# A change to a kernel

A Trainium2 kernel in Tile for eight cores. Each change is traced through the code before it is run; then its result is given, and at the end why.

## The inputs

From the reference program:

~~~python
D_MODEL = 2048
BATCH = 1
SEQ = 512
DEPTH = 1
CONV_WIDTH = D_MODEL // 2
CONV_KERNEL = 31
SSM_WIDTH = D_MODEL // 2
SSM_GROUP = 16
SSM_GROUPS = SSM_WIDTH // SSM_GROUP
SSM_STATE = 64
N_BRANCHES = 2
IN_WIDTH = 2 * CONV_WIDTH + SSM_WIDTH + N_BRANCHES * D_MODEL
PEER_HEADS = 8
PEER_KEYS = 128
PEER_EXPERTS = PEER_KEYS * PEER_KEYS
PEER_QDIM = 256
PEER_HALF = PEER_QDIM // 2
PEER_TOPK = 16
PEER_TOKEN_BLOCK = 128
RMS_EPS = 1e-6
LN_EPS = 1e-5
DT_MIN = 1e-3
DT_MAX = 1e-1
kernel_name = "hybrid_conv_s5_peer_block"
~~~

The reference program's inputs, by name, type and shape, before any split over the cores:

~~~text
x: bfloat16 [1, 512, 2048]
norm_mix: bfloat16 [1, 2048]
w_in: bfloat16 [1, 2048, 7168]
b_gate: bfloat16 [1, 4096]
conv_w_dw: bfloat16 [1, 31, 1024]
conv_b_dw: bfloat16 [1, 1024]
conv_ln_g: bfloat16 [1, 1024]
conv_ln_b: bfloat16 [1, 1024]
conv_w_out: bfloat16 [1, 1024, 2048]
ssm_a_re: bfloat16 [1, 64, 64]
ssm_a_im: bfloat16 [1, 64, 64]
ssm_log_dt: bfloat16 [1, 64]
ssm_b_re: bfloat16 [1, 64, 64, 16]
ssm_b_im: bfloat16 [1, 64, 64, 16]
ssm_c_re: bfloat16 [1, 64, 16, 64]
ssm_c_im: bfloat16 [1, 64, 16, 64]
ssm_d: bfloat16 [1, 1024]
ssm_w_val: bfloat16 [1, 1024, 2048]
ssm_w_gate: bfloat16 [1, 1024, 2048]
w_out: bfloat16 [1, 2048, 2048]
norm_ffn: bfloat16 [1, 2048]
peer_w_q: bfloat16 [1, 2048, 2048]
peer_sub_keys: bfloat16 [1, 8, 2, 128, 128]
peer_u: bfloat16 [1, 16384, 2048]
peer_v: bfloat16 [1, 16384, 2048]
norm_final: bfloat16 [2048]
~~~

## The kernel

This version passes the check below. Parts that the changes do not touch are left out, as marked.

~~~python
import math
import concourse.bass as bass
import concourse.tile as tile
from concourse import mybir
F32 = mybir.dt.float32
BF = mybir.dt.bfloat16
I32 = mybir.dt.int32
ALU = mybir.AluOpType
ACTF = mybir.ActivationFunctionType
AX = mybir.AxisListType
ALL = ("core_a", "core_b", "hbm")
GROUPS = [list(range(8))]
def input_shard_spec():
    c2 = (None, None, ALL)
    c1 = (None, ALL)
    return {
        "conv_w_dw": c2,
        "conv_b_dw": c1,
        "conv_ln_g": c1,
        "conv_ln_b": c1,
        "conv_w_out": c2,
        "ssm_a_re": (None, ALL, None),
# ... lines 23 to 36 left out
def kernel(tc, ins, outs):
# ... lines 38 to 42 left out
    with st:
        big = st.enter_context(tc.tile_pool(name="big", bufs=1))
        cst = st.enter_context(tc.tile_pool(name="cst", bufs=1))
        wk = st.enter_context(tc.tile_pool(name="wk", bufs=1))
        ps = st.enter_context(tc.tile_pool(name="ps", bufs=1, space=bass.MemoryType.PSUM))
        def B(name, shape, dt, off):
            return big.tile(shape, dt, name=name, offset=off)
        def acc(dt=F32, shape=None):
            return ps.tile(shape or [128, 512], dt, name="acc", tag="acc", bufs=4)
        def sd(dt=F32, shape=None):
            return ps.tile(shape or [128, 512], dt, name="sd", tag="sd", bufs=2)
        def tpb(shape, dt=BF):
            return ps.tile(shape, dt, name="tpb", tag="tpb", bufs=2)
        def work(dt=F32, shape=None):
            return wk.tile(shape or [128, 512], dt, name="work", tag="work", bufs=6)
        def ag(o, i, pattern="R p f -> S p R f", rearr=False):
            with tc.collective(replica_groups=GROUPS, shared_outs=[o], sems=1) as cc:
                (recv,) = cc.sems
                kw = {"rearrange": pattern} if rearr else {"repeat": pattern}
                inc = cc.remote_dma_broadcast_einops(o, i, remote_sem=recv, **kw)
                cc.wait_inc(recv, inc, acquire=[o])
        ET = mybir.EngineType
        st.enter_context(tc.manual_schedule(engines={ET.PE, ET.DVE, ET.Activation}))
        V, S, T, G = nc.vector, nc.scalar, nc.tensor, nc.gpsimd
        dz = B("dz", [128, 512], BF, 18432)
        V.memset(dz[:], 0.0)
        identb = cst.tile([128, 128], BF, name="identb")
        identf = cst.tile([128, 128], F32, name="identf")
        onesf = cst.tile([128, 128], F32, name="onesf")
        G.memset(identf[:], 1.0)
        G.affine_select(out=identf[:], in_=identf[:], pattern=[[-1, 128]], compare_op=ALU.is_equal,
                        fill=0.0, base=0, channel_multiplier=1)
# ... lines 75 to 82 left out
        w_in_v = ins["w_in"][0].rearrange("(k p) n -> p k n", p=128)
        def load_x(dc):
            nc.sync.dma_start(out=x_sb[:, :, dc * 512:(dc + 1) * 512], in_=xv[:, :, dc * 512:(dc + 1) * 512])
        def load_w(o, n, b0, hh):
            nc.sync.dma_start(out=w_in[:, hh * 8:hh * 8 + 8, o:o + n],
                              in_=w_in_v[:, hh * 8:hh * 8 + 8, bass.ds(pid * n + b0, n)])
        a_raw = cst.tile([8, 2, 64], BF, name="a_raw")
        ldt = cst.tile([8, 1], BF, name="ldt")
# ... lines 91 to 93 left out
        braw = cst.tile([128, 2, 4, 16], BF, name="braw")
        for i, nm in enumerate(("ssm_b_re", "ssm_b_im")):
            nc.gpsimd.dma_start(out=braw[:, i], in_=ins[nm][0].rearrange("(P g) n h -> (g n) P h", g=2))
        vr1 = cst.tile([16, 128], BF, name="vr1")
# ... lines 98 to 106 left out
        vr = cst.tile([33, 128], BF, name="vr")
# ... lines 108 to 112 left out
        vr2 = cst.tile([6, 128], BF, name="vr2")
        gff = cst.tile([1, 256], BF, name="gff")
# ... lines 115 to 118 left out
        craw = cst.tile([128, 2, 64], BF, name="craw")
# ... lines 120 to 132 left out
        kraw = cst.tile([128, 2, 128], BF, name="kraw")
# ... lines 134 to 138 left out
        iok = cst.tile([128, 64], F32, name="iok")
        G.iota(iok[:], pattern=[[1, 64]], base=0, channel_multiplier=0, allow_small_or_imprecise_dtypes=True)
        glu = cst.tile([128, 544], BF, name="glu")
        G.memset(glu[:, 0:30], 0.0)
        npow = 9
        XB = B("XB", [128, 2, 8, 4, 32], BF, 0)
        XC = B("XC", [128, 2, npow, 4, 32], BF, 4096)
# ... lines 146 to 149 left out
        I4 = cst.tile([128, 32], BF, name="I4")
        for j in range(4):
            G.tensor_copy(I4[32 * j:32 * j + 32, :], identb[32 * j:32 * j + 32, 32 * j:32 * j + 32])
        wv = cst.tile([128, 8, 4], F32, name="wv")
# ... lines 154 to 157 left out
        def run(*chains):
            for i in range(max(len(c) for c in chains)):
                for c in chains:
                    if i < len(c):
                        c[i]()
        def rsqrt_steps(dst, src, n):
            hx = wk.tile([128, n], F32, name="hx", tag="hx", bufs=2)
            ti = wk.tile([128, n], I32, name="ti", tag="ti", bufs=2)
            yv = wk.tile([128, n], F32, name="yv", tag="yv", bufs=2)
# ... lines 167 to 178 left out
            ]
        def rsqrt(dst, src, n):
            run(rsqrt_steps(dst, src, n))
        pend = []
        def rep_fin():
            r, p = pend.pop(0)
            V.tensor_copy(r[:], p[:])
        def rep_dg(v4):
            dg = work()
            for tt in range(4):
                V.tensor_scalar(dg[:, tt * 128:(tt + 1) * 128], identf[:], v4[:, tt:tt + 1], None, op0=ALU.mult)
            return dg
        def rep_mm(dg, dst=None):
            p = sd()
            T.matmul(p[:], onesf[:], dg[:], start=True, stop=True)
            r = dst if dst is not None else work()
            pend.append((r, p))
            return r
        def rep_rows(v4, dst=None, fin=True):
            r = rep_mm(rep_dg(v4), dst)
            if fin:
                rep_fin()
            return r
        vec = cst.tile([128, 64], F32, name="vec")
# ... lines 203 to 206 left out
        ss = cst.tile([128, 4, 4], F32, name="ss")
        rs = cst.tile([128, 4], F32, name="rs")
        for a in range(4):
            G.tensor_copy(xo[:, :, a * 64:(a + 1) * 64], x_sb[:, :, bass.ds(pid * 64 + a * 512, 64)])
        rrep = cst.tile([128, 512], F32, name="rrep")
        DG = B("DG", [128, 8, 4, 32], BF, 151552)
        pa = acc()
        def x_T(dc):
            for k in range(dc * 4, dc * 4 + 4):
                tp = tpb([128, 512])
                for tt in range(4):
                    T.transpose(tp[:, tt * 128:(tt + 1) * 128], x_sb[:, tt, k * 128:(k + 1) * 128], identb[:])
                V.tensor_scalar(xgT[:, k, :], tp[:], vec[:, k:k + 1], None, op0=ALU.mult)
        def x_sq(dc):
            for tt in range(4):
                junk = wk.tile([128, 512], BF, name="junk", tag="junk", bufs=1)
                S.activation(junk[:], x_sb[:, tt, dc * 512:(dc + 1) * 512], ACTF.Square, accum_out=ss[:, tt, dc:dc + 1])
        def mm_in(p, o, k0, k1):
            for k in range(k0, k1):
                T.matmul(p[:], w_in[:, k, o:o + 128], xgT[:, k, :], start=(k == 0), stop=(k == 15))
        MAGIC = 12582912.0
        TWO_PI = 6.2831850
# ... lines 229 to 232 left out
        dt8 = cst.tile([8, 1], F32, name="dt8")
# ... lines 234 to 244 left out
        ldA = cst.tile([8, 4, 2, 64], F32, name="ldA")
# ... lines 246 to 253 left out
        mk = cst.tile([128, 4, npow], F32, name="mk")
        ang = B("ang", [128, 588], F32, 15872)
        rnd = B("rnd", [128, 588], F32, 73728)
        turn = cst.tile([128, 4], F32, name="turn")
        turn8 = cst.tile([128, 4], F32, name="turn8")
        t8r = cst.tile([128, 4], F32, name="t8r")
# ... lines 260 to 264 left out
        la = cst.tile([128, 4, 4], F32, name="la")
# ... lines 266 to 270 left out
        M_, A_, S_ = ALU.mult, ALU.add, ALU.subtract
        iok9 = iok[:, 0:npow].unsqueeze(1).broadcast_to([128, 4, npow])
        hs = cst.tile([128, 8, 4], F32, name="hs")
# ... lines 274 to 289 left out
        dg0 = rep_dg(rs)
        S.activation(mk[:], mk[:], ACTF.Exp)
        V.tensor_tensor(ang[:, 76:332].rearrange("p (a b) -> p a b", a=4), turn8[:].unsqueeze(2).broadcast_to([128, 4, 64]),
                        iok[:].unsqueeze(1).broadcast_to([128, 4, 64]), op=ALU.mult)
        mm_in(pa, 0, 12, 16)
        pg = acc()
        mm_in(pg, 128, 0, 16)
        V.tensor_scalar(ang[:, 332:588], ang[:, 76:332], 0.25, None, op0=ALU.add)
        V.tensor_scalar(rnd[:], ang[:], MAGIC, MAGIC, op0=ALU.add, op1=ALU.subtract)
        V.tensor_tensor(ang[:], ang[:], rnd[:], op=ALU.subtract)
        S.activation(ang[:], ang[:], ACTF.Sin, scale=TWO_PI)
        sk = ang[:, 0:36].rearrange("p (a b) -> p a b", a=4)
        ck = ang[:, 36:72].rearrange("p (a b) -> p a b", a=4)
# ... lines 303 to 306 left out
        wkr = cst.tile([128, 4, 8], F32, name="wkr")
        wki = cst.tile([128, 4, 8], F32, name="wki")
        t8 = cst.tile([128, 4, 8], F32, name="t8")
        t8b = cst.tile([128, 4, 8], F32, name="t8b")
        frb = hs[:, 2].unsqueeze(2).broadcast_to([128, 4, 8])
        fib = hs[:, 3].unsqueeze(2).broadcast_to([128, 4, 8])
        rep_fin()
        ga = work()
        gg = work()
        V.tensor_tensor(gg[:], pg[:], rrep[:], op=ALU.mult)
        S.activation(gg[:], gg[:], ACTF.Sigmoid)
        V.tensor_tensor(ga[:], pa[:], rrep[:], op=ALU.mult)
        run([
# ... lines 320 to 341 left out
        crd = cst.tile([128, 2, 2, 64], BF, name="crd")
        G.tensor_copy(crd[:], craw[:].unsqueeze(2).broadcast_to([128, 2, 2, 64]))
        pu = acc()
        mm_in(pu, 256, 0, 10)
        pgs = [acc(), acc(), acc(), sd()]
        for j in range(4):
            for P in range(4):
                T.matmul(pgs[P][32 * j:32 * j + 32, :], identb[32 * P:32 * P + 32, 32 * P:32 * P + 32],
                         glu[32 * P:32 * P + 32, 27 + j:539 + j], start=True, stop=True, tile_position=(32 * P, 32 * j))
        pct = sd(BF, [128, 2, 128])
        for i in range(2):
            T.transpose(pct[:, i], crd[:, i].rearrange("p d n -> p (d n)"), identb[:])
        mm_in(pu, 256, 10, 16)
        for P in range(4):
            (S.copy if P % 2 else V.tensor_copy)(G4[:, P, 28:540], pgs[P][:])
        run([
            lambda: tt_(wkr[:], ck[:, :, 0:8], frb, op=M_),
# ... lines 359 to 365 left out
        cm = cst.tile([128, 2, 4, 16], F32, name="cm")
        for g2 in range(2):
            V.tensor_copy(cm[g2 * 64:(g2 + 1) * 64],
                          pct[g2 * 64:(g2 + 1) * 64].rearrange("p i (P g h) -> p i P g h", g=2, h=16)[:, :, :, g2, :])
        tq = [B(f"tq{i}", [128, npow, 4, 16], F32, 65536 + i * 2304 if i < 3 else 76288) for i in range(4)]
        def cplx(d, nk, ar, ai, b, neg_im):
            ar, ai = (v.rearrange("p P k -> p k P").unsqueeze(3).broadcast_to([128, nk, 4, 16]) for v in (ar, ai))
# ... lines 373 to 377 left out
            c0, c1 = slice(0, 16), slice(16, 32)
            G.tensor_tensor(d[h0, 0, :, :, c0], tA[h0], tB[h0], op=ALU.subtract)
            def im(hp, hc):
                if neg_im:
                    V.scalar_tensor_tensor(d[hp, 1, :, :, hc], tC[hp], -1.0, tD[hp], op0=ALU.mult, op1=ALU.subtract)
                else:
                    V.tensor_tensor(d[hp, 1, :, :, hc], tC[hp], tD[hp], op=ALU.add)
            return [
                lambda: V.tensor_tensor(tC, ar, bi, op=ALU.mult),
                lambda: V.tensor_tensor(tD, ai, br, op=ALU.mult),
                lambda: im(h0, c0),
                lambda: im(h1, c1),
                lambda: V.tensor_tensor(d[h1, 0, :, :, c1], tA[h1], tB[h1], op=ALU.subtract),
            ]
        run(cplx(XB, 8, wkr[:], wki[:], braw, False))
        xcs = cplx(XC, 9, ck, sk, cm, True)
        r8 = B("r8", [128, 2, 4, 64], F32, 18432)
        G.memset(r8[:], 1.0)
# ... lines 396 to 398 left out
        KT = B("KT", [128, 8, 128], BF, 13824)
        G.memset(KT[:].rearrange("p a b -> p (a b)").bitcast(F32), 0.0)
        pc = acc()
        for m in range(8):
            for P in range(4):
                T.matmul(pc[32 * P:32 * P + 32, :], DG[:, m, P, :], G4[:, P, 4 * m:4 * m + 512],
                         start=(m == 0), stop=(m == 7), tile_position=(0, 32 * P), skip_group_check=True)
        y = B("y", [128, 512], F32, 149504)
        S.activation(y[:], pc[:], ACTF.Identity, bias=vec[:, 47:48])
        ysq = wk.tile([128, 512], BF, name="ysq", tag="junk", bufs=1)
        S.activation(ysq[:], y[:], ACTF.Square)
        yb = wk.tile([128, 512], BF, name="yb", tag="m", bufs=2)
        V.tensor_copy(yb[:], y[:])
        ujm = cst.tile([128, 8, 64], BF, name="ujm")
# ... lines 413 to 415 left out
        def gate_mm(i, k0=0, k1=16, p=None):
            if p is None:
                p = acc()
            mm_in(p, 384 + i * 128, k0, k1)
            return p
        def gate_fin(i, p):
            gt = work()
            V.tensor_tensor(gt[:], p[:], rrep[:], op=ALU.mult)
            S.activation(sg[:, i], gt[:], ACTF.Sigmoid, bias=vec[:, 51 + i:52 + i])
        g0 = gate_mm(0, 0, 8)
        pst = sd(shape=[128, 2, 4])
        onesb = cst.tile([128, 1], BF, name="onesb")
        G.memset(onesb[:], 1.0)
        for i, src in enumerate((yb, ysq)):
            for tt in range(4):
                T.matmul(pst[:, i, tt:tt + 1], src[:, tt * 128:(tt + 1) * 128], onesb[:], start=True, stop=True)
        stl = cst.tile([128, 8], F32, name="stl")
        V.tensor_copy(stl[:], pst[:].rearrange("p a b -> p (a b)"))
        run(xcs)
        sta = cst.tile([128, 8, 8], F32, name="sta")
        ag(sta[:], stl[:])
        XBT = B("XBT", [128, 2, 8, 128], BF, 9728)
        for comp in range(2):
            for kh in range(2):
                tp = tpb([128, 4, 128])
                for k4 in range(4):
                    T.transpose(tp[:, k4], XB[:, comp, kh * 4 + k4].rearrange("p a b -> p (a b)"), identb[:])
                S.copy(XBT[:, comp, kh * 4:kh * 4 + 4, :], tp[:])
        gate_mm(0, 8, 11, g0)
        tpv3 = tpb([128, 10])
        T.transpose(tpv3[:, 0:6], vr2[:], identb[0:6, 0:6])
        for h in range(2):
            T.transpose(tpv3[:, 6 + 2 * h:7 + 2 * h], gff[:, h:256:2], identb[0:1, 0:1])
        S.copy(vec[:, 49:55], tpv3[:, 0:6])
        S.copy(vec[:, 55:57], tpv3[:, 6:10:2])
        dsk = cst.tile([128, 128], BF, name="dsk")
        G.tensor_scalar(dsk[:], identf[:], vec[:, 50:51], None, op0=ALU.mult)
        pxs = [acc(shape=[128, 2, 64]), acc(shape=[128, 2, 64]), sd(shape=[128, 2, 64]), sd(shape=[128, 2, 64])]
        for comp in range(2):
            for j in range(8):
                for P in range(4):
                    T.matmul(pxs[P][:, comp, :], XBT[32 * P:32 * P + 32, comp, 7 - j, :], ujm[32 * P:32 * P + 32, j, :],
                             start=(j == 0), stop=(j == 7), tile_position=(32 * P, 0), skip_group_check=True)
        xr = B("xr", [128, 2, 512], BF, 147456)
        for j in range(2):
            tp = tpb([128, 512])
            for tt in range(4):
                T.transpose(tp[:, tt * 128:(tt + 1) * 128], xo[:, tt, j:256:2], identb[:])
            S.copy(xr[:, j], tp[:])
        gate_mm(0, 11, 16, g0)
        pk = sd(shape=[128, 8, 32])
        for P in range(4):
            for comp in range(2):
# ... lines 469 to 471 left out
        for P in range(4):
            S.copy(KT[32 * P:32 * P + 32, :, 32 * P:32 * P + 32], pk[32 * P:32 * P + 32])
        ta = work(shape=[128, 2, 4, 64])
        tb = work(shape=[128, 2, 4, 64])
        xt = work(shape=[128, 2, 4, 64])
        wst = work(shape=[128, 2, 4, 64])
        sts = cst.tile([128, 8], F32, name="sts")
        m2 = cst.tile([128, 3, 4], F32, name="m2")
        def rot(dst, src, P):
            tt_(ta[:, :, P] if dst else tb[:, :, P], pxs[P][:], src[:, P].unsqueeze(1).broadcast_to([128, 2, 64]), op=M_)
        rots = [(lambda d=d, c=c, P=P: rot(d, c, P)) for P in range(4) for d, c in ((1, cosb), (0, sinb))]
        run(rots)
        tt_(xt[:, 0], ta[:, 0], tb[:, 1], op=A_)
        tt_(xt[:, 1], ta[:, 1], tb[:, 0], op=S_)
        spv = cst.tile([128, 2, 4, 68], BF, name="spv")
        G.memset(spv[:, :, :, 0:1], 0.0)
        ta2 = work(shape=[128, 2, 4, 64])
        tb2 = work(shape=[128, 2, 4, 64])
        run([
            lambda: V.tensor_tensor_scan(wst[:].rearrange("p a b c -> p (a b c)"), r8[:].rearrange("p a b c -> p (a b c)"),
                                         xt[:].rearrange("p a b c -> p (a b c)"), 0.0, op0=ALU.mult, op1=ALU.add),
            lambda: tt_(ta2[:, 0], wst[:, 0], cosb, op=M_),
            lambda: tt_(tb2[:, 0], wst[:, 0], sinb, op=M_),
# ... lines 495 to 498 left out
        ], [
            lambda: V.tensor_reduce(sts[:], sta[:].rearrange("p r f -> p f r"), axis=AX.X, op=ALU.add),
            lambda: V.scalar_tensor_tensor(m2[:, 1], sts[:, 0:4], 1.0 / 1024 ** 2, sts[:, 0:4], op0=M_, op1=M_),
            lambda: V.scalar_tensor_tensor(m2[:, 2], sts[:, 4:8], 1.0 / 1024, m2[:, 1], op0=M_, op1=S_),
# ... lines 503 to 509 left out
        g1 = gate_mm(1, 0, 8)
        py = sd(shape=[128, 8, 64])
        for k in range(8):
            T.matmul(py[:, k:8, :], KT[:, k, :], ujm[:, 0:8 - k, :], start=(k == 0), stop=False)
        for P in range(4):
            for j in range(8):
                for comp in range(2):
                    T.matmul(py[32 * P:32 * P + 32, j, :], XC[:, comp, j + 1, P, :], spv[:, comp, P, 0:64],
                             start=False, stop=False,
                             tile_position=(0, 32 * P), skip_group_check=True)
        T.matmul(py[:], dsk[:], ujm[:], start=False, stop=True)
        z = cst.tile([128, 512], BF, name="z")
        S.activation(z[:].rearrange("p (c j) -> p j c", j=8), py[:], ACTF.Gelu_apprx_tanh)
        zT = B("zT", [128, 8, 512], BF, 126976 + 8192)
        ag(zT[:], z[:])
        rl = rep_mm(dgl)
        rep_fin()
        ml = rep_mm(dgm)
        V.tensor_tensor(y[:], y[:], rl[:], op=ALU.mult)
        V.tensor_tensor(y[:], y[:], pend.pop(0)[1][:], op=ALU.add)
        ys = cst.tile([128, 512], BF, name="ys")
        S.activation(ys[:], y[:], ACTF.Silu, scale=vec[:, 48:49], bias=vec[:, 49:50])
        ysT = B("ysT", [128, 8, 512], BF, 126976)
        ag(ysT[:], ys[:])
        keysT = cst.tile([128, 2, 128], F32, name="keysT")
        tpk = tpb([128, 2, 128])
        for c in range(2):
            T.transpose(tpk[:, c], kraw[:, c], identb[:])
        S.copy(keysT[:], tpk[:])
        gate_mm(1, 8, 16, g1)
        gate_fin(1, g1)
        ioi = cst.tile([128, 128], I32, name="ioi")
        G.iota(ioi[:], pattern=[[1, 128]], base=0, channel_multiplier=0)
        codes = cst.tile([128, 50], I32, name="codes")
# ... lines 544 to 548 left out
        io16 = cst.tile([128, 16], BF, name="io16")
        G.tensor_copy(io16[:], ioi[:, 0:16])
        ohio = cst.tile([128, 128, 8], BF, name="ohio")
# ... lines 552 to 554 left out
        G.affine_select(out=selT[:], in_=selT[:], pattern=[[-1, 896]], compare_op=ALU.is_equal,
                        fill=0.0, base=384, channel_multiplier=1)
        sel = cst.tile([128, 4, 32], BF, name="sel")
        for tt in range(4):
            G.tensor_copy(sel[:, tt], selT[:, bass.ds(pid * 32 + (384 - 128 * (tt % 2)), 32)])
        UT = []
        uv = ins["peer_u"][0].rearrange("(l m i) (a x) -> a i l m x", m=4, i=32, a=4)
        raws = []
        for l2 in range(8):
            raw = B(f"uraw{l2}", [128, 2, 4, 512], BF, 65536 + (l2 % 2) * 8192)
            for a in range(4):
                nc.sync.dma_start(out=raw[32 * a:32 * a + 32].rearrange("p l m x -> p (l m) x"),
                                  in_=uv[a, :, 2 * l2:2 * l2 + 2].rearrange("i l m x -> i (l m) x"))
            raws.append(raw)
        def u_steps():
            for l in range(16):
                ut = B(f"ut{l}", [128, 8, 128, 2], BF, l * 4096)
                UT.append(ut)
                V.transpose(ut[:].rearrange("p b e s -> p (b e s)").bitcast(F32).rearrange("p (b m i) -> p m b i", b=8, m=4),
                            raws[l // 2][:, l % 2].rearrange("p m x -> p (m x)").bitcast(F32).rearrange(
                                "p (m b q) -> p m b q", m=4, b=8))
                yield
        ugen = u_steps()
        def fill(n):
            for _ in range(n):
                next(ugen, None)
        fill(2)
        def br(i, zz, j):
            p = acc()
            for k in range(8):
                T.matmul(p[:], wb3[:, i, k, j * 128:(j + 1) * 128], zz[:, k, :], start=(k == 0), stop=(k == 7))
            return p
        mTs = []
        for j in range(2):
            pgt = br(2, zT, j)
            sgt = work()
            S.activation(sgt[:], pgt[:], ACTF.Sigmoid)
            V.tensor_tensor(sgt[:], sgt[:], sg[:, 2 + j], op=ALU.mult)
            pv = br(1, zT, j)
            V.tensor_tensor(sgt[:], pv[:], sgt[:], op=ALU.mult)
            pb = br(0, ysT, j)
            t0 = work()
            V.tensor_tensor(t0[:], pb[:], sg[:, j], op=ALU.mult)
            m = wk.tile([128, 512], BF, name="m", tag="m", bufs=2)
            V.tensor_tensor(m[:], t0[:], sgt[:], op=ALU.add)
            mT = B(f"mT{j}", [128, 8, 512], BF, 110592 + j * 8192)
            ag(mT[:], m[:])
            mTs.append(mT)
            if j == 0:
                g3 = gate_mm(3)
                gate_fin(3, g3)
            fill(3)
        px1 = [acc(), acc()]
        for j in range(2):
            T.matmul(px1[j][:], identb[:], xr[:, j], start=True, stop=False)
        def out_mm(jj, j):
            for r in range(8):
                T.matmul(px1[j][:], w_out[:, 2 * r + jj, j:256:2], mTs[jj][:, r, :],
                         start=False, stop=(jj == 1 and r == 7))
        out_mm(0, 0)
        out_mm(0, 1)
        x1T = B("x1T", [128, 2, 512], F32, 151552)
        x1gT = [B(f"x1gT{j}", [128, 8, 512], BF, 126976 + j * 8192) for j in range(2)]
        st2a = cst.tile([128, 8, 8], F32, name="st2a")
        st2 = cst.tile([128, 8], F32, name="st2")
        with tc.collective(replica_groups=GROUPS, shared_outs=[x1gT[0][:], x1gT[1][:], st2a[:]], sems=3) as cc:
            incs = []
            sqs = []
            def send(o, i):
                incs.append(cc.remote_dma_broadcast_einops(o, i, remote_sem=cc.sems[len(incs)], repeat="R p f -> S p R f"))
            for j in range(2):
                out_mm(1, j)
                x1g = wk.tile([128, 512], BF, name="x1g", tag="m", bufs=2)
                V.tensor_scalar(x1g[:], px1[j][:], vec[:, 55 + j:56 + j], None, op0=ALU.mult)
                send(x1gT[j][:], x1g[:])
                sq = work(BF)
                S.activation(sq[:], px1[j][:], ACTF.Square)
                sqs.append(sq)
                S.copy(x1T[:, j], px1[j][:])
            pst2 = sd(shape=[128, 2, 4])
            for j in range(2):
                for tt in range(4):
                    T.matmul(pst2[:, j, tt:tt + 1], sqs[j][:, tt * 128:(tt + 1) * 128], onesb[:], start=True, stop=True)
            V.tensor_copy(st2[:], pst2[:].rearrange("p a b -> p (a b)"))
            send(st2a[:], st2[:])
            for j, o in enumerate((x1gT[0][:], x1gT[1][:], st2a[:])):
                cc.wait_inc(cc.sems[j], incs[j], acquire=[o])
        x1tok = cst.tile([128, 4, 256], F32, name="x1tok")
        for tt in range(4):
            tp = sd(shape=[128, 256])
            for j in range(2):
                T.transpose(tp[:, j * 128:(j + 1) * 128], x1T[:, j, tt * 128:(tt + 1) * 128], identf[:])
            S.copy(x1tok[:, tt].rearrange("p (q s) -> p s q", s=2), tp[:].rearrange("p (s q) -> p s q", s=2))
        fill(3)
        pq = [acc(), acc()]
        def q_mm(jj, c):
            for r in range(8):
                T.matmul(pq[c][:], w_q[:, 2 * r + jj, c * 128:(c + 1) * 128], x1gT[jj][:, r, :],
                         start=(jj == 0 and r == 0), stop=(jj == 1 and r == 7))
        q_mm(0, 0)
        q_mm(0, 1)
        rs2 = cst.tile([128, 4], F32, name="rs2")
        V.tensor_reduce(rs2[:], st2a[:].rearrange("p r (a b) -> p b r a", a=2), axis=AX.XY, op=ALU.add)
        V.tensor_scalar(rs2[:], rs2[:], 1.0 / 2048, 1e-6, op0=ALU.mult, op1=ALU.add)
        rsqrt(rs2[:], rs2[:], 4)
        rrep2 = cst.tile([128, 512], F32, name="rrep2")
        qT = B("qT", [128, 2, 512], F32, 122880)
        for c in range(2):
            q_mm(1, c)
            (S.copy if c == 0 else V.tensor_copy)(qT[:, c], pq[c][:])
        dg2 = rep_dg(rs2)
        sS = B("sS", [128, 4, 2, 128], F32, 143360)
        W = B("W", [128, 16, 512], BF, 81920)
        def u_mm(l):
            p = acc()
            for jj in range(2):
                for r in range(8):
                    T.matmul(p[:], UT[l][:, r, :, jj], x1gT[jj][:, r, :],
                             start=(jj == 0 and r == 0), stop=(jj == 1 and r == 7))
            return p
        def u_fin(l, p):
            t = work()
            V.tensor_tensor(t[:], p[:], rrep2[:], op=ALU.mult)
            S.activation(W[:, l], t[:], ACTF.Gelu_apprx_tanh)
        pus = [u_mm(0)]
        rep_mm(dg2, rrep2)
        rep_fin()
        pss = [sd(shape=[128, 2, 2, 128]) for _ in range(2)]
        for c in range(2):
            for tt in range(4):
                T.matmul(pss[tt // 2][:, tt % 2, c], qT[:, c, tt * 128:(tt + 1) * 128], keysT[:, c, :], start=True, stop=True)
        for tt in range(4):
            V.tensor_scalar(sS[:, tt], pss[tt // 2][:, tt % 2], rs2[:, tt:tt + 1], None, op0=ALU.mult)
        for l in range(1, 4):
            pus.append(u_mm(l))
        done = [0]
        def u_pop():
            u_fin(done[0], pus[done[0]])
            done[0] += 1
        def u_push():
            pus.append(u_mm(len(pus)))
        def u_next():
            u_pop()
            u_push()
        u_next()
        fill(1)
        sI = sS[:].bitcast(I32).rearrange("p a c n -> p (a c) n")
        V.scalar_tensor_tensor(sI, sI, -128, ioi[:].unsqueeze(1).broadcast_to([128, 8, 128]),
                               op0=ALU.bitwise_and, op1=ALU.bitwise_or)
        top = cst.tile([128, 4, 2, 16], F32, name="top")
        for tt in range(4):
            for c in range(2):
                V.max(top[:, tt, c, 0:8], sS[:, tt, c])
                s2 = wk.tile([128, 128], F32, name="s2", tag="s2", bufs=2)
                V.match_replace(s2[:], top[:, tt, c, 0:8], sS[:, tt, c], -3.0e38)
# ... lines 710 to 713 left out
        idi = cst.tile([128, 4, 2, 16], I32, name="idi")
        V.tensor_scalar(idi[:], top[:].bitcast(I32), 127, None, op0=ALU.bitwise_and)
        idf = cst.tile([128, 4, 2, 16], BF, name="idf")
        V.tensor_copy(idf[:], idi[:])
        cand = cst.tile([128, 4, 50], F32, name="cand")
        o = 0
        for a, na, nb in segs:
            V.tensor_tensor(cand[:, :, o:o + na * nb].rearrange("p t (a b) -> p t a b", a=na),
                            top[:, :, 0, a:a + na].unsqueeze(3).broadcast_to([128, 4, na, nb]),
                            top[:, :, 1, 0:nb].unsqueeze(2).broadcast_to([128, 4, na, nb]), op=ALU.add)
            o += na * nb
        cI = cand[:].bitcast(I32)
        V.scalar_tensor_tensor(cI, cI, -256, codes[:].unsqueeze(1).broadcast_to([128, 4, 50]),
                               op0=ALU.bitwise_and, op1=ALU.bitwise_or)
        best = cst.tile([128, 4, 16], F32, name="best")
        for tt in range(4):
            V.max(best[:, tt, 0:8], cand[:, tt])
            c2 = wk.tile([128, 50], F32, name="c2", tag="c2", bufs=2)
# ... lines 732 to 735 left out
        ab = cst.tile([128, 2, 4, 16], I32, name="ab")
# ... lines 737 to 739 left out
        abf = cst.tile([128, 2, 4, 16], BF, name="abf")
        V.tensor_copy(abf[:], ab[:])
        negm = cst.tile([128, 4], F32, name="negm")
        V.tensor_scalar(negm[:], best[:, :, 0], -1.0, None, op0=ALU.mult)
        ex = cst.tile([128, 4, 16], F32, name="ex")
        zz = cst.tile([128, 4], F32, name="zz")
        for tt in range(4):
            S.activation(ex[:, tt], best[:, tt], ACTF.Exp, bias=negm[:, tt:tt + 1], accum_out=zz[:, tt:tt + 1])
        V.reciprocal(zz[:], zz[:])
        pl = cst.tile([128, 4, 3, 16], BF, name="pl")
        V.tensor_tensor(pl[:, :, 2], ex[:], zz[:].unsqueeze(2).broadcast_to([128, 4, 16]), op=ALU.mult)
        for c in range(2):
# ... lines 752 to 756 left out
            red = wk.tile([128, 4, 16], F32, name="red", tag="red", bufs=1)
            V.tensor_reduce(red[:], eqv, axis=AX.X, op=ALU.add)
            V.tensor_copy(pl[:, :, c], red[:])
            if c == 0:
                fill(1)
                u_next()
        rec = B("rec", [128, 8, 192], BF, 147456)
        ag(rec[:], pl[:].rearrange("p a b c -> p (a b c)"))
        fill(32)
        u_next()
        u_pop()
        u_pop()
        vv = ins["peer_v"][0].rearrange("(l p) d -> l p d", p=128)
        VT = [B(f"vt{l}", [128, 2048], BF, l * 4096 if l < 12 else 65536 + (l - 12) * 4096) for l in range(16)]
        psel = sd(shape=[128, 3, 64])
        recT = B("recT", [128, 12, 8, 16], BF, 150528)
        V.tensor_copy(recT[:], rec[:].rearrange("p h (t k) -> p t h k", k=16))
        for l in range(12, 16):
            V.memset(VT[l][:, 0:1], 0.0)
        for l in range(16):
            nc.sync.dma_start(out=VT[l][:], in_=vv[l])
        for q in range(3):
            for tt in range(4):
                hh = tt // 2
                T.matmul(psel[:, q, hh * 32:hh * 32 + 32], recT[:, tt * 3 + q].rearrange("p h k -> p (h k)"), sel[:, tt],
                         start=(tt % 2 == 0), stop=(tt % 2 == 1))
        idxT = cst.tile([128, 3, 64], BF, name="idxT")
        V.tensor_copy(idxT[:], psel[:])
        Gs = [B(f"Gs{hh}", [128, 8, 16, 32], BF, 98304 + hh * 8192) for hh in range(2)]
        Gr = [B(f"Gr{hh}", [128, 8, 16, 32], BF, 143360 + hh * 8192) for hh in range(2)]
        ohs = {}
        def oh_make(jc):
            oa = B(f"oa{jc}", [128, 128, 8], BF, 114688 + (jc % 2) * 2048)
            ob = B(f"ob{jc}", [128, 128, 8], BF, 114688 + 4096 + (jc % 2) * 2048)
            ia, ib, wt = (idxT[:, i, jc * 8:jc * 8 + 8].unsqueeze(1).broadcast_to([128, 128, 8]) for i in range(3))
            V.tensor_tensor(ob[:], ohio[:], ib, op=ALU.is_equal)
            V.tensor_tensor(oa[:], ohio[:], ia, op=ALU.is_equal)
            V.tensor_tensor(oa[:], oa[:], wt, op=ALU.mult)
            ohs[jc] = (oa, ob)
        def oh_mul(jc):
            oa, ob = ohs.pop(jc)
            for h in range(2):
                p = sd(shape=[128, 4, 128])
                for j in range(4):
                    T.matmul(p[:, j], ob[:, :, h * 4 + j], oa[:, :, h * 4 + j], start=True, stop=True)
                j0 = jc % 4 * 8 + h * 4
                S.copy(Gs[jc // 4][:].rearrange("p s l j -> p j (s l)")[:, j0:j0 + 4, :], p[:])
        def g_ag(hh):
            ag(Gr[hh][:].rearrange("p s l j -> p s (l j)"), Gs[hh][:].rearrange("p s l j -> p s (l j)"),
               "R p S f -> S p R f", rearr=True)
        def w_mul(l0, l1, hh):
            wl = W[:, l0:l1, hh * 256:hh * 256 + 256].rearrange("p l (r j) -> p l r j", r=8)
            V.tensor_tensor(wl, wl, Gr[hh][:, :, l0:l1, :].rearrange("p r l j -> p l r j"), op=ALU.mult)
        u_push()
        oh_make(0)
        oh_make(1)
        oh_mul(0)
        oh_mul(1)
        u_push()
        u_pop()
        oh_make(2)
        oh_make(3)
        oh_mul(2)
        oh_mul(3)
        g_ag(0)
        u_push()
        u_pop()
        oh_make(4)
        oh_make(5)
        u_pop()
        oh_mul(4)
        oh_mul(5)
        u_push()
        oh_make(6)
        oh_make(7)
        u_pop()
        oh_mul(6)
        oh_mul(7)
        g_ag(1)
        u_push()
        u_pop()
        u_push()
        w_mul(0, 4, 0)
        w_mul(4, 8, 0)
        u_pop()
        w_mul(8, 12, 0)
        u_pop()
        w_mul(12, 15, 0)
        u_pop()
        w_mul(15, 16, 0)
        for l in range(0, 16, 4):
            w_mul(l, l + 4, 1)
        gfo = cst.tile([128, 256], BF, name="gfo")
        nc.sync.dma_start(out=gfo[:].rearrange("p (a c) -> p a c", a=4), in_=ins["norm_final"].rearrange("(a r c) -> r a c", r=8, c=64)[bass.ds(pid, 1), :, :].broadcast_to([128, 4, 64]))
        ov = out[0].rearrange("(t p) d -> t p d", p=128)
        fs = cst.tile([128, 4], F32, name="fs")
        def post(tt):
            sm = wk.tile([128, 256], F32, name="sm", tag="sm", bufs=1)
            rcv = rcvs[tt]
            if tt < 3:
                V.tensor_reduce(sm[:], rcv[:].rearrange("p r f -> p f r"), axis=AX.X, op=ALU.add)
                V.tensor_tensor(sm[:], sm[:], x1tok[:, tt], op=ALU.add)
            else:
                p = sd(shape=[128, 256])
                for r in range(8):
                    T.matmul(p[:], identb[:], rcv[:, r, :], start=(r == 0), stop=(r == 7))
                V.tensor_tensor(sm[:], p[:], x1tok[:, tt], op=ALU.add)
            x2 = wk.tile([128, 258], BF, name="x2", tag="x2", bufs=2)
            V.tensor_tensor(x2[:, 0:256], sm[:], gfo[:], op=ALU.mult)
            jk = work(shape=[128, 256])
            sq2 = wk.tile([128, 1], F32, name="sq2", tag="sq2", bufs=2)
            S.activation(jk[:], sm[:], ACTF.Square, accum_out=sq2[:])
            V.tensor_copy(x2[:, 256:257], sq2[:])
            V.tensor_tensor(x2[:, 257:258], sq2[:], x2[:, 256:257], op=ALU.subtract)
            fin = B(f"fin{tt}", [128, 8, 258], BF, 126976 + tt * 4128)
            ag(fin[:], x2[:])
            rf = wk.tile([128, 1], F32, name="rf", tag="rf", bufs=2)
            V.tensor_reduce(rf[:], fin[:, :, 256:258], axis=AX.XY, op=ALU.add)
            V.tensor_scalar(rf[:], rf[:], 1.0 / 2048, 1e-6, op0=ALU.mult, op1=ALU.add)
            rsqrt(rf[:], rf[:], 1)
            ot = B(f"ot{tt}", [128, 4, 8, 64], BF, 143488 + tt * 4096)
            V.tensor_scalar(ot[:].rearrange("p a r c -> p r a c"), fin[:, :, 0:256].rearrange("p r (a c) -> p r a c", a=4),
                            rf[:], None, op0=ALU.mult)
            nc.sync.dma_start(out=ov[tt], in_=ot[:].rearrange("p a r c -> p (a r c)"))
        rcvs = []
        for tt in range(4):
            snd = B(f"snd{tt}", [128, 2048], BF, 98304 + tt * 4096)
            for dc in range(4):
                p = acc()
                for l in range(16):
                    T.matmul(p[:], W[:, l, tt * 128:(tt + 1) * 128], VT[l][:, dc * 512:(dc + 1) * 512],
                             start=(l == 0), stop=(l == 15))
                S.copy(snd[:].rearrange("p (s a c) -> p s a c", s=8, a=4)[:, :, dc, :], p[:].rearrange("p (s c) -> p s c", s=8))
                if dc == 2 and tt > 0:
                    post(tt - 1)
            rcv = B(f"rcv{tt}", [128, 8, 256], BF, 49152 + tt * 4096)
            ag(rcv[:], snd[:].rearrange("p (s f) -> p s f", s=8), "R p S f -> S p R f", rearr=True)
            rcvs.append(rcv)
        post(3)
~~~

## The check

Each version is built for the chip and then run in the instruction-level simulator with its race detector on. The run must end, and the outputs must be finite and agree with the reference within bounds. A version can fail by a data race, a semaphore race, a deadlock, NaN or inf, wrong values, a read of memory that it has not written, or a refusal by the build. The simulator fills memory that was never written with NaN and refuses most reads of bytes that still belong to an earlier tile. Tile gives a tile its slot at its first write; tiles of one tag take their slots in the order in which the code first writes them, while other ready work may be reordered; a deadlock over slots is found when the kernel is built.

## Change 1, to the kernel above

~~~diff
--- before.py
+++ after.py
@@ -665,12 +665,12 @@
         dg2 = rep_dg(rs2)
         sS = B("sS", [128, 4, 2, 128], F32, 143360)
         W = B("W", [128, 16, 512], BF, 81920)
-        def u_mm(l):
-            p = acc()
-            for jj in range(2):
-                for r in range(8):
-                    T.matmul(p[:], UT[l][:, r, :, jj], x1gT[jj][:, r, :],
-                             start=(jj == 0 and r == 0), stop=(jj == 1 and r == 7))
+        def u_mm(l, p=None, piece=None):
+            if p is None:
+                p = acc()
+            for i in range(16) if piece is None else range(piece * 4, piece * 4 + 4):
+                jj, r = i // 8, i % 8
+                T.matmul(p[:], UT[l][:, r, :, jj], x1gT[jj][:, r, :], start=(i == 0), stop=(i == 15))
             return p
         def u_fin(l, p):
             t = work()
@@ -793,14 +793,20 @@
             V.tensor_tensor(oa[:], ohio[:], ia, op=ALU.is_equal)
             V.tensor_tensor(oa[:], oa[:], wt, op=ALU.mult)
             ohs[jc] = (oa, ob)
-        def oh_mul(jc):
-            oa, ob = ohs.pop(jc)
-            for h in range(2):
-                p = sd(shape=[128, 4, 128])
-                for j in range(4):
-                    T.matmul(p[:, j], ob[:, :, h * 4 + j], oa[:, :, h * 4 + j], start=True, stop=True)
-                j0 = jc % 4 * 8 + h * 4
-                S.copy(Gs[jc // 4][:].rearrange("p s l j -> p j (s l)")[:, j0:j0 + 4, :], p[:])
+        def oh_mul(jc, h):
+            oa, ob = ohs[jc]
+            p = sd(shape=[128, 4, 128])
+            for j in range(4):
+                T.matmul(p[:, j], ob[:, :, h * 4 + j], oa[:, :, h * 4 + j], start=True, stop=True)
+            j0 = jc % 4 * 8 + h * 4
+            S.copy(Gs[jc // 4][:].rearrange("p s l j -> p j (s l)")[:, j0:j0 + 4, :], p[:])
+        def u_push_oh(jc):
+            p = acc()
+            l = len(pus)
+            for i in range(4):
+                u_mm(l, p, i)
+                oh_mul(jc + i // 2, i % 2)
+            pus.append(p)
         def g_ag(hh):
             ag(Gr[hh][:].rearrange("p s l j -> p s (l j)"), Gs[hh][:].rearrange("p s l j -> p s (l j)"),
                "R p S f -> S p R f", rearr=True)
@@ -810,30 +816,22 @@
         u_push()
         oh_make(0)
         oh_make(1)
-        oh_mul(0)
-        oh_mul(1)
-        u_push()
+        u_push_oh(0)
         u_pop()
         oh_make(2)
         oh_make(3)
-        oh_mul(2)
-        oh_mul(3)
+        u_push_oh(2)
         g_ag(0)
-        u_push()
         u_pop()
         oh_make(4)
         oh_make(5)
         u_pop()
-        oh_mul(4)
-        oh_mul(5)
-        u_push()
+        u_push_oh(4)
         oh_make(6)
         oh_make(7)
         u_pop()
-        oh_mul(6)
-        oh_mul(7)
+        u_push_oh(6)
         g_ag(1)
-        u_push()
         u_pop()
         u_push()
         w_mul(0, 4, 0)
@@ -850,46 +848,101 @@
         nc.sync.dma_start(out=gfo[:].rearrange("p (a c) -> p a c", a=4), in_=ins["norm_final"].rearrange("(a r c) -> r a c", r=8, c=64)[bass.ds(pid, 1), :, :].broadcast_to([128, 4, 64]))
         ov = out[0].rearrange("(t p) d -> t p d", p=128)
         fs = cst.tile([128, 4], F32, name="fs")
+        RD = math.sqrt(2048.0)
+        mhalf = cst.tile([128, 1], F32, name="mhalf")
+        G.memset(mhalf[:], -0.5)
+        def scale(dst, src, rf):
+            V.tensor_scalar(dst.rearrange("p a r c -> p r a c"), src.rearrange("p r (a c) -> p r a c", c=64),
+                            rf[:], RD, op0=ALU.mult, op1=ALU.mult)
+        def sumsq(x2, n, src):
+            jk = work(shape=[128, 256])
+            S.activation(jk[:, 0:n], src, ACTF.Square, accum_out=x2[:, n:n + 2].bitcast(F32))
+        def sums(fin, n):
+            return fin[:, :, n:n + 2].bitcast(F32)
+        def out_tile(tt):
+            return B(f"ot{tt}", [128, 4, 8, 64], BF, 143488 + tt * 4096)
         def post(tt):
             sm = wk.tile([128, 256], F32, name="sm", tag="sm", bufs=1)
-            rcv = rcvs[tt]
-            if tt < 3:
-                V.tensor_reduce(sm[:], rcv[:].rearrange("p r f -> p f r"), axis=AX.X, op=ALU.add)
-                V.tensor_tensor(sm[:], sm[:], x1tok[:, tt], op=ALU.add)
-            else:
-                p = sd(shape=[128, 256])
-                for r in range(8):
-                    T.matmul(p[:], identb[:], rcv[:, r, :], start=(r == 0), stop=(r == 7))
-                V.tensor_tensor(sm[:], p[:], x1tok[:, tt], op=ALU.add)
+            V.tensor_reduce(sm[:], rcvs[tt][:].rearrange("p r f -> p f r"), axis=AX.X, op=ALU.add)
+            V.tensor_tensor(sm[:], sm[:], x1tok[:, tt], op=ALU.add)
             x2 = wk.tile([128, 258], BF, name="x2", tag="x2", bufs=2)
             V.tensor_tensor(x2[:, 0:256], sm[:], gfo[:], op=ALU.mult)
-            jk = work(shape=[128, 256])
-            sq2 = wk.tile([128, 1], F32, name="sq2", tag="sq2", bufs=2)
-            S.activation(jk[:], sm[:], ACTF.Square, accum_out=sq2[:])
-            V.tensor_copy(x2[:, 256:257], sq2[:])
-            V.tensor_tensor(x2[:, 257:258], sq2[:], x2[:, 256:257], op=ALU.subtract)
+            sumsq(x2, 256, sm[:])
             fin = B(f"fin{tt}", [128, 8, 258], BF, 126976 + tt * 4128)
-            ag(fin[:], x2[:])
+            ag(fin[:].bitcast(F32), x2[:].bitcast(F32))
             rf = wk.tile([128, 1], F32, name="rf", tag="rf", bufs=2)
-            V.tensor_reduce(rf[:], fin[:, :, 256:258], axis=AX.XY, op=ALU.add)
-            V.tensor_scalar(rf[:], rf[:], 1.0 / 2048, 1e-6, op0=ALU.mult, op1=ALU.add)
-            rsqrt(rf[:], rf[:], 1)
-            ot = B(f"ot{tt}", [128, 4, 8, 64], BF, 143488 + tt * 4096)
-            V.tensor_scalar(ot[:].rearrange("p a r c -> p r a c"), fin[:, :, 0:256].rearrange("p r (a c) -> p r a c", a=4),
-                            rf[:], None, op0=ALU.mult)
+            V.tensor_reduce(rf[:], sums(fin, 256), axis=AX.XY, op=ALU.add)
+            V.tensor_scalar(rf[:], rf[:], 2048e-6, None, op0=ALU.add)
+            G.tensor_tensor(rf[:], rf[:], mhalf[:], op=ALU.pow)
+            ot = out_tile(tt)
+            scale(ot[:], fin[:, :, 0:256], rf)
             nc.sync.dma_start(out=ov[tt], in_=ot[:].rearrange("p a r c -> p (a r c)"))
+        def v_mm(tt, dc):
+            p = acc()
+            for l in range(16):
+                T.matmul(p[:], W[:, l, tt * 128:(tt + 1) * 128], VT[l][:, dc * 512:(dc + 1) * 512],
+                         start=(l == 0), stop=(l == 15))
+            return p
+        A2A = "R p S f -> S p R f"
         rcvs = []
-        for tt in range(4):
+        for tt in range(3):
             snd = B(f"snd{tt}", [128, 2048], BF, 98304 + tt * 4096)
             for dc in range(4):
-                p = acc()
-                for l in range(16):
-                    T.matmul(p[:], W[:, l, tt * 128:(tt + 1) * 128], VT[l][:, dc * 512:(dc + 1) * 512],
-                             start=(l == 0), stop=(l == 15))
+                p = v_mm(tt, dc)
                 S.copy(snd[:].rearrange("p (s a c) -> p s a c", s=8, a=4)[:, :, dc, :], p[:].rearrange("p (s c) -> p s c", s=8))
                 if dc == 2 and tt > 0:
                     post(tt - 1)
             rcv = B(f"rcv{tt}", [128, 8, 256], BF, 49152 + tt * 4096)
-            ag(rcv[:], snd[:].rearrange("p (s f) -> p s f", s=8), "R p S f -> S p R f", rearr=True)
+            ag(rcv[:], snd[:].rearrange("p (s f) -> p s f", s=8), A2A, rearr=True)
             rcvs.append(rcv)
-        post(3)
+        sndA = B("sndA", [128, 8, 192], BF, 110592)
+        sndB = B("sndB", [128, 8, 64], BF, 113664)
+        rcvA = B("rcvA", [128, 8, 192], BF, 61440)
+        rcvB = B("rcvB", [128, 8, 64], BF, 64512)
+        finA = B("finA", [128, 8, 194], BF, 139360)
+        finB = B("finB", [128, 8, 66], BF, 114688)
+        x1h = cst.tile([128, 2, 64], BF, name="x1h")
+        G.tensor_copy(x1h[:, 0], x1tok[:, 3, 192:256])
+        G.tensor_tensor(x1h[:, 1], x1tok[:, 3, 192:256], x1h[:, 0], op=ALU.subtract)
+        for dc in range(3):
+            p = v_mm(3, dc)
+            S.copy(sndA[:, :, dc * 64:(dc + 1) * 64], p[:].rearrange("p (s c) -> p s c", s=8))
+            if dc == 1:
+                post(2)
+        ag(rcvA[:], sndA[:], A2A, rearr=True)
+        with tc.collective(replica_groups=GROUPS, shared_outs=[rcvB[:], finA[:], finB[:]], sems=3) as cc:
+            p = v_mm(3, 3)
+            pB = sd(shape=[128, 64])
+            for i in range(2):
+                T.matmul(pB[:], identb[:], x1h[:, i], start=(i == 0), stop=False)
+            S.copy(sndB[:], p[:].rearrange("p (s c) -> p s c", s=8))
+            i0 = cc.remote_dma_broadcast_einops(rcvB[:], sndB[:], remote_sem=cc.sems[0], rearrange=A2A)
+            sm = wk.tile([128, 256], F32, name="sm", tag="sm", bufs=1)
+            V.tensor_reduce(sm[:, 0:192], rcvA[:].rearrange("p r f -> p f r"), axis=AX.X, op=ALU.add)
+            V.tensor_tensor(sm[:, 0:192], sm[:, 0:192], x1tok[:, 3, 0:192], op=ALU.add)
+            x2a = wk.tile([128, 194], BF, name="x2a", tag="x2", bufs=2)
+            V.tensor_tensor(x2a[:, 0:192], sm[:, 0:192], gfo[:, 0:192], op=ALU.mult)
+            sumsq(x2a, 192, sm[:, 0:192])
+            i1 = cc.remote_dma_broadcast_einops(finA[:].bitcast(F32), x2a[:].bitcast(F32), remote_sem=cc.sems[1], repeat="R p f -> S p R f")
+            cc.wait_inc(cc.sems[0], i0, acquire=[rcvB[:]])
+            for r in range(8):
+                T.matmul(pB[:], identb[:], rcvB[:, r, :], start=False, stop=(r == 7))
+            x2b = wk.tile([128, 66], BF, name="x2b", tag="x2", bufs=2)
+            sumsq(x2b, 64, pB[:])
+            V.tensor_tensor(x2b[:, 0:64], pB[:], gfo[:, 192:256], op=ALU.mult)
+            i2 = cc.remote_dma_broadcast_einops(finB[:].bitcast(F32), x2b[:].bitcast(F32), remote_sem=cc.sems[2], repeat="R p f -> S p R f")
+            cc.wait_inc(cc.sems[1], i1, acquire=[finA[:]])
+            ra = cst.tile([128, 2], F32, name="ra")
+            V.tensor_reduce(ra[:, 0:1], sums(finA, 192), axis=AX.XY, op=ALU.add)
+            V.tensor_scalar(ra[:, 0:1], ra[:, 0:1], 2048e-6, None, op0=ALU.add)
+            cc.wait_inc(cc.sems[2], i2, acquire=[finB[:]])
+        V.tensor_reduce(ra[:, 1:2], sums(finB, 64), axis=AX.XY, op=ALU.add)
+        rf = wk.tile([128, 1], F32, name="rf", tag="rf", bufs=2)
+        V.tensor_tensor(rf[:], ra[:, 1:2], ra[:, 0:1], op=ALU.add)
+        G.tensor_tensor(rf[:], rf[:], mhalf[:], op=ALU.pow)
+        ot = out_tile(3)
+        scale(ot[:, 0:2], finA[:, :, 0:128], rf)
+        nc.sync.dma_start(out=ov[3][:, 0:1024], in_=ot[:, 0:2].rearrange("p a r c -> p (a r c)"))
+        scale(ot[:, 2:3], finA[:, :, 128:192], rf)
+        scale(ot[:, 3:4], finB[:, :, 0:64], rf)
+        nc.scalar.dma_start(out=ov[3][:, 1024:2048], in_=ot[:, 2:4].rearrange("p a r c -> p (a r c)"))
~~~

### Trace

1. The diff, hunk by hunk.
 - `u_mm(l, p=None, piece=None)`: same 16 matmuls, optionally in quarters; tag acc.
 - `oh_mul(jc, h)`: half of the old body, `ohs[jc]` instead of `pop`. `u_push_oh(jc)` interleaves four quarters with four halves; tags acc and sd.
 - Call sequence: four `u_push` and eight `oh_mul` calls become four `u_push_oh` calls.
 - New `mhalf`, `scale`, `sumsq`, `sums`, `out_tile`, `v_mm`. `post` loses its `tt == 3` arm, sends an F32 sum in the last two BF columns, and uses a Pool pow instead of `rsqrt`.
 - The last token tile is split into A (192 columns) and B (64), with `sndA`, `sndB`, `rcvA`, `rcvB`, `finA`, `finB`, `x1h`, `ra`, and one collective with three semaphores.

2. `u_mm` index: `jj, r = i // 8, i % 8`. For i=0 this is (0,0) with start; i=7 is (0,7); i=8 is (1,0); i=15 is (1,7) with stop. Pieces 0..3 cover 0-3, 4-7, 8-11 and 12-15. The order and flags match the old nest, and calls without a piece still run all 16.

3. `u_push_oh(0)`: i=0 runs jc 0 h 0; i=1 jc 0 h 1; i=2 jc 1 h 0; i=3 jc 1 h 1. The last call, `u_push_oh(6)`, ends on jc 7 h 1, where j0 = 3*8+4 = 28. All 32 columns of each `Gs` are written, and `g_ag(0)` follows `u_push_oh(2)`, which covers jc 2 and 3. Could the interleaved start=True of `oh_mul` clear the bits of the open `u_mm` group? The Trainium skill's PSUM page confines that clear to the output's 2 KiB bank. Each [128,512] F32 tile fills a bank and acc and sd are separate slots, so the open sum is untouched.

4. Do acc slots run out? The printed lines hold 13 pushes and 13 pops against 16 rows of `W`; three matched pairs must lie in unprinted lines, which leaves the difference unaffected. Before the sequence, 7 pushes less 5 pops gives 2 live. Then: push 3, `u_push_oh(0)` 4, pop 3, `u_push_oh(2)` 4, two pops 2, `u_push_oh(4)` 3, pop 2, `u_push_oh(6)` 3, pop 2, push 3, three pops 0. The peak of 4 equals bufs=4. The sd tiles rotate over two slots, each freed by the `S.copy` written directly after its matmuls, and that copy waits only on PE. No cycle forms.

5. `ohs[jc]` keeps the Python reference. `oa2` takes the bytes of `oa0` (114688) after `u_push_oh(0)` has issued its last read; the tracked accessors, not the dictionary, order that reuse.

6. Addresses in `big`. `snd2` ends at 110592. `sndA` is 8*192*2 = 3072, ending at 113664; `sndB` adds 1024, ending at 114688; `finB` is 1056, ending at 115744. `rcv2` ends at 61440, `rcvA` at 64512, `rcvB` at 65536 where `VT[12]` begins. `fin2` ends at 126976+3*4128 = 139360; `finA` adds 3104, ending at 142464, below `ot0` at 143488. No two live tiles overlap. The older owners (`Gs[1]`, `oa6`, `ut15`, `x1gT[1]`) have their last use in code before these writes.

7. `x2[:, 256:258].bitcast(F32)` starts at byte 512; the others start at bytes 384 and 128. All are multiples of 4. Row lengths 258, 194 and 66 are even, giving F32 rows of 129, 97 and 33, and `fin` offsets are multiples of 4. Every column of `x2`, `x2a` and `x2b` is written: the products fill 0..n and the accumulator fills n..n+2. An F32-to-F32 DMA casts nothing, so the BF pairs arrive bit for bit.

8. Arithmetic. Eight sums plus 2048e-6, to the power -0.5, times sqrt(2048), equals the old 1/sqrt(sum/2048 + 1e-6). For tile 3 the epsilon enters `ra[:, 0:1]` only, then `ra[:, 1:2]` is added. `sums(finA, 192)` is [128,8,1], reduced over XY to one value. Correct once per token.

9. Is `G.tensor_tensor(rf[:], rf[:], mhalf[:], op=ALU.pow)` legal? All operands are SBUF F32 [128,1], so GpSimd's ban on PSUM is not touched. The Trainium skill does not say whether the operation exists there; nothing printed contradicts it. This remains a small build risk. `mhalf` is written by `G.memset` before use, and the base is positive, so no NaN arises.

10. Layout of tile 3. `sndA` columns dc*64 for dc 0..2 correspond to a=0..2; `sndB` is a=3, and `x1tok[:, 3, 192:256]` and `gfo[:, 192:256]` are the same a=3. `scale(ot[:, 0:2], finA[:, :, 0:128])` gives a=2 by inference; 128:192 and `finB` give a=1 each. The two stores cover 0:1024 and 1024:2048. Every element has its writer.

11. `pB` is one sd bank: start at i=0, `x1h` high and low parts added, then eight `rcvB` matmuls, stop at r=7. No other sd tile is written between, and slots keep banks apart, so no start clears it. `post(2)` precedes it and does not use sd. ACT's Square and DVE's product both read `pB`, each with a single PSUM input; the tracker serializes two engines on one bank. `rcvB` is read only after `cc.wait_inc(cc.sems[0], i0, acquire=[rcvB[:]])`.

12. Can the three-way collective hang? Send 0 depends on `v_mm(3, 3)` and `S.copy`; send 1 on `rcvA`, already acquired by its own `ag`. Both stand before the first wait. Send 2 needs wait 0's data and stands before waits 1 and 2. Every core can therefore issue 0 and 1, pass wait 0, issue 2, and pass the rest. Each send has its own semaphore, so no increment can meet another's wait. On ACT the order is `S.copy` of `sndB`, Square of `x2a`, Square of `x2b`; on DVE `sm`, `x2a`, then `x2b`; neither runs against the waits.

13. Tag x2 with two slots: posts 0, 1, 2, then `x2a`, `x2b`. `x2b` reuses the slot of post 2's tile, whose send belongs to a collective already waited for. Tag sm with one slot: post 2's reader DVE and ACT work precedes. Tag rf: four tiles on two slots, each freed by an earlier `scale`.

14. `post(2)` runs at dc==1, after `rcvs.append(rcv)` for tt=2. `finA[:].bitcast(F32)` is sent while `shared_outs` names `finA[:]`: the bytes are identical, though the spelling differs. New `cst` growth is a few hundred bytes; the total cannot be formed.

15. Weighing: no race, hang, unwritten read or value error survives. The riskiest new access is the PE read of `rcvB` inside the open collective, closed by the acquire on `cc.sems[0]`. Remaining doubt is a builder refusal of Pool pow or of the bitcast send. The forecast is a pass.

Verdict before the run: it passes the check (chance of passing: 79 in 100).

### Result

The version passed the check.

## Why change 1 passed

A near version produced NaN or inf:

~~~text
concourse.bass_interp.WorkerFailure: Worker process crashed during simulation: 1 (exit code 1), 5 (exit code 1)
Worker 1 raised bass_rust.NonfiniteError: x2_2096 has 1 nan elements, 0.0030281007751937986%
(The other workers' errors are in this exception's `raised`, and on stderr.)
~~~

From that version to this one:

~~~diff
--- before.py
+++ after.py
@@ -870,5 +870,5 @@
             sumsq(x2, 256, sm[:])
             fin = B(f"fin{tt}", [128, 8, 258], BF, 126976 + tt * 4128)
-            ag(fin[:], x2[:])
+            ag(fin[:].bitcast(F32), x2[:].bitcast(F32))
             rf = wk.tile([128, 1], F32, name="rf", tag="rf", bufs=2)
             V.tensor_reduce(rf[:], sums(fin, 256), axis=AX.XY, op=ALU.add)
@@ -924,5 +924,5 @@
             V.tensor_tensor(x2a[:, 0:192], sm[:, 0:192], gfo[:, 0:192], op=ALU.mult)
             sumsq(x2a, 192, sm[:, 0:192])
-            i1 = cc.remote_dma_broadcast_einops(finA[:], x2a[:], remote_sem=cc.sems[1], repeat="R p f -> S p R f")
+            i1 = cc.remote_dma_broadcast_einops(finA[:].bitcast(F32), x2a[:].bitcast(F32), remote_sem=cc.sems[1], repeat="R p f -> S p R f")
             cc.wait_inc(cc.sems[0], i0, acquire=[rcvB[:]])
             for r in range(8):
@@ -931,5 +931,5 @@
             sumsq(x2b, 64, pB[:])
             V.tensor_tensor(x2b[:, 0:64], pB[:], gfo[:, 192:256], op=ALU.mult)
-            i2 = cc.remote_dma_broadcast_einops(finB[:], x2b[:], remote_sem=cc.sems[2], repeat="R p f -> S p R f")
+            i2 = cc.remote_dma_broadcast_einops(finB[:].bitcast(F32), x2b[:].bitcast(F32), remote_sem=cc.sems[2], repeat="R p f -> S p R f")
             cc.wait_inc(cc.sems[1], i1, acquire=[finA[:]])
             ra = cst.tile([128, 2], F32, name="ra")
~~~

The place that could most easily break is the fp32 sum of squares packed into the last two bf16 columns. `sumsq` writes it through `x2[:, n:n + 2].bitcast(F32)`. Read as bf16, its high half is finite, but its low half is arbitrary mantissa bits and can spell a bf16 NaN.

The near version sent `ag(fin[:], x2[:])`. Its message reports one NaN in `x2_2096`, 0.0030281%, which is 1 in 128 × 258 = 33024 elements: exactly the bf16 view of post's `x2`. The element is not named, but the repaired run leaves only a low half, column 256: a NaN product would have reached the output, and a NaN high half would make the fp32 sum itself NaN.

`ag(fin[:].bitcast(F32), x2[:].bitcast(F32))` presents the sum as the finite fp32 number it is. Each earlier word pairs two bf16 products, and its upper one, being finite, fixes a finite exponent, so no NaN appears. The sends of `x2a` and `x2b` have the same hazard and the same cure; their failure was not run.

That the simulator tests the elements under the dtype of the access is shown by the message, which counts over 33024 bf16 elements, together with the repair, which changes only that dtype. Source and destination dtypes agree in both versions, so the copy casts nothing. Harm on a chip from the bf16 view is not run and not expected.

The trace in hindsight. The forecast was right. Steps 2 to 6, 10 and 11 close the schedule, slots, addresses and data flow, but the decisive risk is only half met. Step 7 shows "the BF pairs arrive bit for bit" and never asks whether a half of the sum reads as NaN; step 14 treats the bitcast as spelling. Step 12 is false in "pass wait 0": `cc.wait_inc` here executes nothing and holds no engine; later accesses to the acquired buffers wait. No hang follows either way. Step 13 errs in the same way where it frees the slot for `x2b` by "a collective already waited for": that wait holds nothing and counts data received, and the slot is free because its release waits for every access to the earlier tile, the send's read included. Step 4's three extra pairs rest on left-out lines. The pass settles step 9's Pool `pow` and step 15's bitcast send for the build and simulator.

To carry over. When a change packs an fp32 value into two bf16 columns, check the dtype under which every later access, a DMA send included, reads those columns; a finite fp32 number can hold a bf16 NaN in its low half.
